# A change to a kernel

A Trainium2 kernel in Tile. Each change is traced through the code before it is run; then its result is given, and at the end why.

## The inputs

From the reference program:

~~~python
D_MODEL = 1024
BATCH = 1
SEQ = 512
DEPTH = 2
D_MIX = D_MODEL
CHUNK = 128
A_GROUPS = 4
A_WIDTH = D_MIX // 4
A_HEAD = A_WIDTH // A_GROUPS
B_GROUPS = 4
B_WIDTH = D_MIX // 4
CONV_W = 3
C_HEADS = 4
C_WIDTH = D_MIX // 2
C_HEAD = C_WIDTH // C_HEADS
ROPE_BASE = 10000.0
D_PROJ = 2 * A_WIDTH + 3 * B_WIDTH + 4 * C_WIDTH
D_FF = 2816
MACARON = 0.5
EPS = 1e-6
kernel_name = "hybrid_gmlp_shortconv_retention_macaron"
_drawn_inputs = setup_inputs
def setup_inputs(seed: int = 0) -> dict:
    key = jax.random.key(seed)
    ks = jax.random.split(key, 18)
    f32 = jnp.float32
    def w(k, shape, fan_in):
        return jax.random.normal(k, shape, f32) * (fan_in ** -0.5)
    def gain(k, shape):
        return 1.0 + 0.1 * jax.random.normal(k, shape, f32)
    return {
        "x": jax.random.normal(ks[0], (BATCH, SEQ, D_MODEL), f32),
        "ffn1_norm": gain(ks[1], (DEPTH, D_MODEL)),
        "ffn1_w_gate": w(ks[2], (DEPTH, D_MODEL, D_FF), D_MODEL),
        "ffn1_w_up": w(ks[3], (DEPTH, D_MODEL, D_FF), D_MODEL),
        "ffn1_w_down": w(ks[4], (DEPTH, D_FF, D_MODEL), D_FF),
        "mix_norm": gain(ks[5], (DEPTH, D_MODEL)),
        "w_in": w(ks[6], (DEPTH, D_MODEL, D_PROJ), D_MODEL),
        "gmlp_v_norm": gain(ks[7], (DEPTH, A_WIDTH)),
        "gmlp_w_s": w(ks[8], (DEPTH, A_GROUPS, CHUNK, CHUNK), CHUNK),
        "gmlp_b_s": 1.0 + 0.1 * jax.random.normal(ks[9], (DEPTH, A_GROUPS, CHUNK), f32),
        "conv_w": w(ks[10], (DEPTH, CONV_W, B_WIDTH), CONV_W),
        "ret_gn": gain(ks[11], (DEPTH, C_WIDTH)),
        "w_out": w(ks[12], (DEPTH, D_MIX, D_MODEL), D_MIX),
        "ffn2_norm": gain(ks[13], (DEPTH, D_MODEL)),
        "ffn2_w_gate": w(ks[14], (DEPTH, D_MODEL, D_FF), D_MODEL),
        "ffn2_w_up": w(ks[15], (DEPTH, D_MODEL, D_FF), D_MODEL),
        "ffn2_w_down": w(ks[16], (DEPTH, D_FF, D_MODEL), D_FF),
        "final_norm": gain(ks[17], (D_MODEL,)),
    }
def setup_inputs(seed=0):
    import zlib
    import numpy as np
    out = dict(_drawn_inputs(seed))
    spreads = {}
    factors = {}
    for name, (base, spread) in spreads.items():
        noise = np.random.default_rng([zlib.crc32(name.encode()), seed]).standard_normal(out[name].shape)
        drawn = base * np.exp(spread * noise) if base else spread * noise
        out[name] = __import__('jax').numpy.asarray(drawn.astype(out[name].dtype))
    for name, factor in factors.items():
        out[name] = (out[name] * factor).astype(out[name].dtype)
    return out
~~~

## The kernel

This version passes the check below.

~~~python
import math
from contextlib import ExitStack
import concourse.bass as bass
import concourse.tile as tile
from concourse import bass_utils, mybir
from concourse.masks import make_identity
from concourse._compat import with_exitstack
F32 = mybir.dt.float32
F32R = mybir.dt.float32r
AF = mybir.ActivationFunctionType
ALU = mybir.AluOpType
AX = mybir.AxisListType
P = 128
D = 1024
T = 512
DEPTH = 2
FF = 2816
KT = D // P
FT = FF // P
NCH = T // P
HEADS = 4
AG = 4
AH = 64
EPS = 1e-6
KP = KT // 2
FP = FT // 2
H = T // 2
CHUNKS = ((0, 2), (2, 4), (4, 6), (6, 8), (8, 11))
A11, A12, A22, S1, S2, S3, Z4 = range(7)
G1, GM, G2 = 0, 8, 16
GV, GN, CW = 24, 26, 30
PER = 36
NPAR = DEPTH * PER
C_COS, C_SIN, C_DEC, C_XI, C_ZETA = 0, 512, 1024, 1536, 2048
NCON = 2052
@with_exitstack
def trunk(ctx, tc, xt, w_gu1, w_dn1, w_in, w_out, w_gu2, w_dn2, w_last, par, con, wst, bst, gain, out):
    nc = tc.nc
    cpool = ctx.enter_context(tc.tile_pool(name="cpool", bufs=1))
    xpool = ctx.enter_context(tc.tile_pool(name="xpool", bufs=1))
    wpool = ctx.enter_context(tc.tile_pool(name="wpool", bufs=1))
    spool = ctx.enter_context(tc.tile_pool(name="spool", bufs=2))
    pp = ctx.enter_context(tc.tile_pool(name="pp", bufs=8, space=bass.MemoryType.PSUM))
    stage = {}
    def bank(name):
        return pp.tile([P, T], F32, tag="ps", name=name)
    def big(name, dt=F32):
        return stage["pool"].tile([P, 2 * T], dt, tag="h", name=name, bufs=11)
    uid = [0]
    def uniq(s):
        uid[0] += 1
        return f"{s}{uid[0]}"
    xp = [xpool.tile([P, 2 * T], F32, tag=f"x{m}", name=f"x{m}") for m in range(KP)]
    x = [xp[k // 2][:, (k % 2) * T : (k % 2 + 1) * T] for k in range(KT)]
    pcol = cpool.tile([P, NPAR], F32, name="pcol")
    nc.scalar.dma_start(pcol, par)
    pneg = cpool.tile([P, NPAR], F32, name="pneg")
    nc.vector.tensor_scalar(pneg, pcol, -1.0, None, ALU.mult)
    ones = cpool.tile([P, P], F32, name="ones")
    nc.vector.memset(ones, 1.0)
    mhalf = cpool.tile([P, 16], F32, name="mhalf")
    nc.vector.memset(mhalf, -0.5)
    table = cpool.tile([P, 1], F32, name="table")
    nc.scalar.copy(table, mhalf[:, 0:1])
    ident = cpool.tile([P, P], F32, name="ident")
    make_identity(nc, ident)
    def parts(hi, lo, src):
        nc.scalar.copy(hi, src)
        nc.vector.tensor_tensor(lo, src, hi.bitcast(F32), ALU.subtract)
    def load(src):
        n = src.shape[-1] * (src.shape[1] if len(src.shape) == 3 else 1)
        raw = wpool.tile([P, 1024], F32, tag="pt", name=uniq("raw"), bufs=3)
        w = wpool.tile([P, 2048], F32R, tag="w2", name=uniq("w"), bufs=3)
        to = raw[:, :n] if len(src.shape) == 2 else raw[:, :n].rearrange("p (d c) -> p d c", d=src.shape[1])
        nc.sync.dma_start(to, src)
        parts(w[:, :n], w[:, 1024 : 1024 + n], raw[:, :n])
        return w[:, :1024], w[:, 1024:]
    C = KP * P
    def fetch(src):
        raw = wpool.tile([P, 5 * C], F32, tag="rawq", name=uniq("rawq"), bufs=2)
        s3 = src.rearrange("p (n c) -> p n c", n=4)
        two = raw[:, : 4 * C].rearrange("p (n s c) -> p n s c", n=2, s=2)
        nc.sync.dma_start(two[:, :, 1, :], s3[:, 3:4, :].broadcast_to([P, 2, C]))
        nc.gpsimd.dma_start(
            two[:, :, 1, :], src.rearrange("p (n s c) -> p n s c", n=2, s=2)[:, :, 0, :], accum_op=ALU.add
        )
        nc.sync.dma_start(two[:, :, 0, :], s3[:, :2, :])
        state["fetched"] = nc.sync.dma_start(raw[:, 4 * C :], s3[:, 2, :])
        return raw
    def forms(raw):
        s = [raw[:, i * C : (i + 1) * C] for i in range(5)]
        d = wpool.tile([P, 6 * C], F32R, tag="w3", name=uniq("wd"), bufs=2)
        hi, lo = d[:, : 3 * C], d[:, 3 * C :]
        two = lambda t: t.rearrange("p (n c) -> p n c", n=2)
        parts(two(hi[:, : 2 * C]), two(lo[:, : 2 * C]), two(raw[:, : 4 * C])[:, :, :C])
        parts(hi[:, 2 * C :], lo[:, 2 * C :], s[4])
        nc.vector.tensor_tensor(s[4], s[1], s[4], ALU.add)
        a = wpool.tile([P, 2048], F32R, tag="w2", name=uniq("wa"), bufs=3)
        parts(a[:, : 2 * C], a[:, 2 * C :], raw[:, 3 * C :])
        nc.vector.tensor_tensor(s[2], s[4], s[2], ALU.add)
        b = wpool.tile([P, 2048], F32R, tag="w2", name=uniq("wb"), bufs=3)
        parts(b[:, : 2 * C], b[:, 2 * C :], raw[:, C : 3 * C])
        part = lambda t, n, i: (t[:, i * C : (i + 1) * C], t[:, (n + i) * C : (n + i + 1) * C])
        return {1: part(d, 3, 0), 2: part(d, 3, 1), 3: part(d, 3, 2), 7: part(a, 2, 0), 6: part(a, 2, 1),
                5: part(b, 2, 0), 4: part(b, 2, 1)}
    def load_plain(src):
        raw = wpool.tile([P, 5 * C], F32, tag="rawq", name=uniq("rawp"), bufs=2)
        nc.sync.dma_start(raw[:, : 4 * C], src)
        d = wpool.tile([P, 6 * C], F32R, tag="w3", name=uniq("wd"), bufs=2)
        e = wpool.tile([P, 2048], F32R, tag="w2", name=uniq("we"), bufs=3)
        parts(d[:, : 3 * C], d[:, 3 * C :], raw[:, : 3 * C])
        parts(e[:, :C], e[:, C : 2 * C], raw[:, 3 * C : 4 * C])
        part = lambda t, n, i: (t[:, i * C : (i + 1) * C], t[:, (n + i) * C : (n + i + 1) * C])
        return part(d, 3, 0), part(d, 3, 1), part(d, 3, 2), part(e, 1, 0)
    def mm3(ps, ah, al, bh, bl, first, last, **kw):
        nc.tensor.matmul(ps, lhsT=ah, rhs=bh, start=first, stop=False, **kw)
        nc.tensor.matmul(ps, lhsT=ah, rhs=bl, start=False, stop=False, **kw)
        nc.tensor.matmul(ps, lhsT=al, rhs=bh, start=False, stop=last, **kw)
    split = parts
    state = {}
    warm_ps = bank("warm")
    xf = [None] * KP
    def form(m, i):
        return xf[m][:, i * H : (i + 1) * H], xf[m][:, (7 + i) * H : (8 + i) * H]
    def xh(k):
        return xf[k // 2][:, (k % 2) * T : (k % 2 + 1) * T]
    def xl(k):
        return xf[k // 2][:, 2 * T + (k % 2) * T : 2 * T + (k % 2 + 1) * T]
    def scratch(i, name):
        if stage["tags"] is None:
            return big(uniq(name))
        if i == 2:
            return stage["pool"].tile([P, 4 * T], F32, tag="hp", name=uniq(name), bufs=4)
        return stage["pool"].tile([P, 2 * T], F32, tag=stage["tags"][i], name=uniq(name), bufs=2)
    def gained(m, k, gcol, hi, lo, c):
        g = pcol[:, gcol + 2 * m + k : gcol + 2 * m + k + 1]
        src = x[2 * m + k][:, c]
        nc.scalar.activation(hi, src, AF.Copy, scale=g)
        nc.vector.scalar_tensor_tensor(lo, src, g, hi.bitcast(F32), ALU.mult, ALU.subtract)
    def norm_pair(m, gcol, sums):
        f = xpool.tile([P, 14 * H], F32R, tag=f"xf{m}", name=uniq("xf"))
        xf[m] = f
        if not sums:
            for k in range(2):
                gained(m, k, gcol, xh(2 * m + k), xl(2 * m + k), slice(0, T))
            return
        gained(m, 0, gcol, f[:, :H], f[:, 7 * H : 8 * H], slice(0, H))
        gained(m, 1, gcol, f[:, H : 3 * H], f[:, 8 * H : 10 * H], slice(0, T))
    def norm_sums(m, gcol):
        f, k = xf[m], 2 * m
        w = scratch(1, "xw")
        v = scratch(0, "xv")[:, :T]
        g = gcol + k
        nc.scalar.activation(v, x[k + 1], AF.Copy, scale=pcol[:, g + 1 : g + 2])
        a12, a22 = v[:, :H], v[:, H:]
        s1, s2, s3, z4 = [w[:, i * H : (i + 1) * H] for i in range(4)]
        nc.vector.scalar_tensor_tensor(s1, x[k][:, H:], pcol[:, g : g + 1], a22, ALU.mult, ALU.subtract)
        nc.vector.scalar_tensor_tensor(s2, x[k][:, :H], pneg[:, g : g + 1], s1, ALU.mult, ALU.add)
        nc.vector.scalar_tensor_tensor(s3, s2, -1.0, a22, ALU.mult, ALU.subtract)
        nc.vector.tensor_tensor(z4, s2, a12, ALU.add)
        parts(f[:, 3 * H : 7 * H], f[:, 10 * H :], w)
    def squares(m):
        sq = scratch(1, "sq")
        nc.scalar.activation(sq, xp[m], AF.Square)
        if m == 0:
            state["acc"] = spool.tile([P, T], F32, tag="acc", name=uniq("acc"), bufs=1)
            nc.vector.tensor_tensor(state["acc"], sq[:, :T], sq[:, T:], ALU.add)
        else:
            for i in range(2):
                nc.vector.tensor_tensor(state["acc"], state["acc"], sq[:, i * T : (i + 1) * T], ALU.add)
    def norm_columns():
        acc = state["acc"]
        ps = bank(uniq("pss"))
        for n in range(NCH):
            nc.tensor.matmul(ps[:, n : n + 1], lhsT=acc[:, n * P : (n + 1) * P], rhs=ones[:, 0:1], start=True, stop=True)
        ms = spool.tile([P, NCH], F32, tag="ms", name=uniq("ms"))
        nc.vector.tensor_scalar(ms, ps[:, :NCH], 1.0 / D, EPS, ALU.mult, ALU.add)
        rc = spool.tile([P, NCH], F32, tag="rc", name=uniq("rc"))
        nc.gpsimd.tensor_tensor(rc, ms, mhalf[:, :NCH], ALU.pow)
        state["rc"] = rc
    def norm_rows():
        rc = state["rc"]
        pr = bank(uniq("psr"))
        dg = scratch(2, "dg")
        for n in range(NCH):
            d = dg[:, n * P : (n + 1) * P]
            nc.vector.tensor_scalar(d, ident, rc[:, n : n + 1], None, ALU.mult)
            nc.tensor.matmul(pr[:, n * P : (n + 1) * P], lhsT=ones, rhs=d, start=True, stop=True)
        rr = spool.tile([P, T], F32, tag="rr", name=uniq("rr"), bufs=1)
        nc.scalar.copy(rr, pr)
        state["rr"] = rr
    MOVING = {1: A11, 2: A12, 3: Z4, 4: A22, 5: S1, 6: S2, 7: S3}
    WHEN = {1: 0, 2: 1, 6: 3, 5: 4, 7: 6, 3: 9, 4: 12}
    def product(ps, n, w, first, pairs=range(KP)):
        hi, lo = w[n]
        for m in pairs:
            bh, bl = form(m, MOVING[n])
            c = slice(m * P, (m + 1) * P)
            one = first and m == pairs[0]
            nc.tensor.matmul(ps, lhsT=hi[:, c], rhs=bh, start=one, stop=False, skip_group_check=True)
            nc.tensor.matmul(ps, lhsT=hi[:, c], rhs=bl, start=False, stop=False, skip_group_check=True)
            nc.tensor.matmul(ps, lhsT=lo[:, c], rhs=bh, start=False, stop=m == pairs[-1], skip_group_check=True)
    def down_raw(l, w_dn, d, f0, n):
        raw = wpool.tile([P, 1024], F32, tag="pt", name=uniq("rawd"), bufs=3)
        nc.sync.dma_start(raw[:, : n * P], w_dn[l, d, :, f0 * P : (f0 + n) * P])
        return raw
    def down_parts(raw, n):
        w = wpool.tile([P, 12 * P], F32R, tag="wdn", name=uniq("wdn"), bufs=2)
        parts(w[:, : n * P], w[:, 6 * P : (6 + n) * P], raw[:, : n * P])
        return w
    def down_products(p, w, hs, first, last):
        n = len(hs)
        for f in range(n):
            hi, lo = w[:, f * P : (f + 1) * P], w[:, (6 + f) * P : (7 + f) * P]
            mm3(p, hi, lo, hs[f][0], hs[f][1], first and f == 0, last and f == n - 1)
    def block_down(p, l, w_dn, d, f0, hs, first, last):
        down_products(p, down_parts(down_raw(l, w_dn, d, f0, len(hs)), len(hs)), hs, first, last)
    def add_down(d, p):
        nc.vector.scalar_tensor_tensor(x[d], p, 0.5, x[d], ALU.mult, ALU.add)
    def gate_up(w_gu, first, others, tail, from_start=False):
        quads = [(p, j) for p in range(FP) for j in range(2)]
        steps = [(7 * q + t, 0, q, n) for q in range(len(quads)) for n, t in WHEN.items()]
        steps += [(t, 1, None, work) for t, work in others]
        steps.sort(key=lambda e: e[:2])
        live, gates, raws = {}, {}, {}
        def ahead(q):
            if q < len(quads) and q not in raws:
                raws[q] = fetch(w_gu[quads[q][0], quads[q][1]])
        def begin(q):
            p, j = quads[q]
            ahead(q)
            c = stage["pool"].tile([P, 2 * T], F32, tag="gu"[j], name=uniq("gu"[j]), bufs=2)
            live[q] = {"w": forms(raws[q]), "c": c}
            ahead(q + 1)
        def quarter(q, i):
            return live[q]["c"][:, i * H : (i + 1) * H]
        def psum(q, name):
            if name not in live[q]:
                live[q][name] = bank(uniq(name))[:, :H]
            return live[q][name]
        def matmuls(q, n, pairs=range(KP)):
            name = {1: "pa", 2: "pb", 3: "pc", 4: "pa", 5: "pc", 6: "pa", 7: "pa"}[n]
            fresh_bank = name not in live[q]
            product(psum(q, name), n, live[q]["w"], fresh_bank, pairs)
        def after(q, n):
            c11, c21, c12, c22 = [quarter(q, i) for i in range(4)]
            b = live[q]
            if n == 1:
                state["copied"] = nc.scalar.copy(c11, b["pa"])
            elif n == 2:
                nc.vector.tensor_tensor(c11, b["pb"], c11, ALU.add)
            elif n == 6:
                state["copied"] = nc.scalar.copy(c12, b["pa"])
            elif n == 5:
                state["copied"] = nc.scalar.copy(c22, b["pc"])
            elif n == 7:
                nc.vector.tensor_tensor(c22, c22, b["pa"], ALU.subtract)
            elif n == 3:
                nc.vector.tensor_tensor(c12, b["pc"], c12, ALU.subtract)
            else:
                nc.scalar.copy(c21, b["pa"])
                done(q)
        def done(q):
            p, j = quads[q]
            c = live.pop(q)["c"]
            if j == 0:
                c3 = c.rearrange("p (f t) -> p f t", f=2)
                rr = state["rr"].unsqueeze(1).broadcast_to([P, 2, T])
                nc.vector.tensor_tensor(c3, c3, rr, ALU.mult)
                nc.scalar.activation(c, c, AF.Silu)
                nc.vector.tensor_tensor(c3, c3, rr, ALU.mult)
                gates[p] = c
            else:
                nc.vector.tensor_tensor(c, c, gates.pop(p), ALU.mult)
                h = stage["pool"].tile([P, 4 * T], F32R, tag="hp", name=uniq("h"), bufs=4)
                parts(h[:, : 2 * T], h[:, 2 * T :], c)
                for i in range(2):
                    first.append((h[:, i * T : (i + 1) * T], h[:, (2 + i) * T : (3 + i) * T]))
        if from_start:
            norms = start(w_gu, live, done)
            skip = lambda q, n: q < 2
        else:
            begin(0)
            begin(1)
            for m in range(KP):
                for q in (0, 1):
                    for n in (1, 2):
                        ps = psum(q, ("pa", "pb")[n - 1])
                        hi, lo = live[q]["w"][n]
                        bh, bl = form(m, MOVING[n])
                        c = slice(m * P, (m + 1) * P)
                        mm3(ps, hi[:, c], lo[:, c], bh, bl, m == 0, m == KP - 1, skip_group_check=True)
            for q in (0, 1):
                for n in (1, 2):
                    after(q, n)
            wait = lambda: None
            norms = [wait, wait, norm_columns, wait, wait, norm_rows]
            skip = lambda q, n: q < 2 and n < 3
        for _, kind, q, n in steps:
            if kind:
                n()
                continue
            if skip(q, n):
                continue
            if q not in live:
                begin(q)
            matmuls(q, n)
            if norms:
                norms.pop(0)()
            after(q, n)
        tail()
    def start(w_gu, live, done):
        for k in range(12):
            warm = warm_ps[:, (k % 4) * P : (k % 4 + 1) * P]
            nc.tensor.matmul(warm, lhsT=ones, rhs=ones, start=True, stop=True)
        pool = stage["pool"]
        extra = pool.tile([P, 4 * T], F32R, tag="hp", name="a21", bufs=4)
        a21 = [(extra[:, m * H : (m + 1) * H], extra[:, (4 + m) * H : (5 + m) * H]) for m in range(KP)]
        weights = {}
        for m in range(KP):
            nc.sync.dma_start(xp[m], xt[:, 2 * m : 2 * m + 2, :])
            norm_pair(m, G1, True)
            gained(m, 0, G1, a21[m][0], a21[m][1], slice(H, T))
            if m == 0:
                weights[0] = load_plain(w_gu[0, 0])
        weights[1] = load_plain(w_gu[0, 1])
        for m in range(KP):
            norm_sums(m, G1)
        for j in range(2):
            b11, b21, b22, b12 = weights[j]
            ps = [bank(uniq("pg")) for _ in range(2)]
            for m in range(KP):
                c = slice(m * P, (m + 1) * P)
                kw = {"skip_group_check": True}
                for i, w in ((0, b21), (1, b22)):
                    hi, lo = xf[m][:, H : 3 * H], xf[m][:, 8 * H : 10 * H]
                    mm3(ps[i], w[0][:, c], w[1][:, c], hi, lo, m == 0, False, **kw)
                for i, w in ((0, b11), (1, b12)):
                    for t, a in ((slice(0, H), form(m, A11)), (slice(H, T), a21[m])):
                        mm3(ps[i][:, t], w[0][:, c], w[1][:, c], a[0], a[1], False, m == KP - 1, **kw)
            c = pool.tile([P, 2 * T], F32, tag="gu"[j], name=uniq("gu"[j]), bufs=2)
            for i in range(2):
                nc.scalar.copy(c[:, i * T : (i + 1) * T], ps[i])
            live[j] = {"c": c}
        for m in range(KP):
            squares(m)
        def rows():
            norm_rows()
            done(0)
            done(1)
        wait = lambda: None
        return [wait] * 5 + [norm_columns] + [wait] * 2 + [rows]
    def schedule(l, w_dn, hs):
        def run(d, p0, p1):
            p = bank(uniq("pdn"))
            block_down(p, l, w_dn, d, 2 * p0, hs[2 * p0 : 2 * p1], True, True)
            add_down(d, p)
        held = {}
        def fetch_first(d):
            with tc.issue_after(state["fetched"].ins):
                held[d] = down_raw(l, w_dn, d, 0, 2 * CHUNKS[0][1])
        def split_first(d):
            with tc.issue_after(state["copied"].ins):
                held[d] = down_parts(held[d], 2 * CHUNKS[0][1])
        def run_first(d):
            p = bank(uniq("pdn"))
            down_products(p, held.pop(d), hs[: 2 * CHUNKS[0][1]], True, True)
            add_down(d, p)
        jobs = []
        for p0, p1 in CHUNKS[:-1]:
            for d in range(KT):
                t = 14 * p1 + 10 + 3.5 * d
                if p0:
                    jobs.append((t, lambda d=d, p0=p0, p1=p1: run(d, p0, p1)))
                else:
                    jobs.append((t - 10, lambda d=d: fetch_first(d)))
                    jobs.append((t - 4, lambda d=d: split_first(d)))
                    jobs.append((t, lambda d=d: run_first(d)))
        return jobs
    def ffn(l, w_gu, w_dn, after):
        with tc.tile_pool(name=uniq("ffn"), bufs=1, reuse_waits="tile") as pool:
            stage["pool"], stage["tags"] = pool, "gu"
            hs, opened = [], {}
            p0, p1 = CHUNKS[-1]
            f0, f1, f2 = 2 * p0, 2 * p1 - 2, 2 * p1
            def open_block(d):
                opened[d] = bank(uniq("pdn"))
                block_down(opened[d], l, w_dn, d, f0, hs[f0:f1], True, False)
            others = schedule(l, w_dn, hs)
            others += [(14 * p1 + t, lambda d=d: open_block(d)) for d, t in enumerate((0, 3, 6, 7))]
            def tail():
                hi, lo = load(w_dn[l, :4, :, f1 * P : f2 * P].rearrange("d p c -> p d c"))
                for d in range(KT):
                    if d in opened:
                        for i in range(2):
                            c = slice((2 * d + i) * P, (2 * d + i + 1) * P)
                            h = hs[f1 + i]
                            mm3(opened[d], hi[:, c], lo[:, c], h[0], h[1], False, i == 1)
                    else:
                        opened[d] = bank(uniq("pdn"))
                        block_down(opened[d], l, w_dn, d, f0, hs[f0:f2], True, True)
                    add_down(d, opened[d])
                    after(d)
            gate_up(w_gu[l], hs, others, tail, l == 0 and w_gu is w_gu1)
    def last_ffn(l, w_gu, w_dn):
        pool = ctx.enter_context(tc.tile_pool(name="last", bufs=1, reuse_waits="tile"))
        stage["pool"], stage["tags"] = pool, "gu"
        xtok, hs, ps = {}, [], {}
        p0, p1 = CHUNKS[-1]
        f0, nf = 2 * p0, 2 * (p1 - p0)
        deps = spool.tile([P, 1], F32, tag="deps", name=uniq("deps"))
        nc.vector.memset(deps, D * EPS)
        def turn(s):
            pt = [bank(uniq("pxt")) for _ in range(NCH)]
            for n in range(NCH):
                for j in range(4):
                    nc.tensor.transpose(pt[n][:, j * P : (j + 1) * P], x[4 * s + j][:, n * P : (n + 1) * P], ident)
            tok = [xpool.tile([P, 2 * T], F32, tag=f"x{2 * s + j}", name=uniq("xtok")) for j in range(2)]
            for n in range(NCH):
                xtok[n, s] = tok[n // 2][:, (n % 2) * T : (n % 2 + 1) * T]
                nc.scalar.copy(xtok[n, s], pt[n])
        def part(w, f, n, s):
            hi, lo = w
            t, c = slice(n * P, (n + 1) * P), slice(s * T, (s + 1) * T)
            if (n, s) not in ps:
                ps[n, s] = bank(uniq("pdn"))
            h = hs[f0 + f]
            mm3(ps[n, s], h[0][:, t], h[1][:, t], hi[:, c], lo[:, c], f == 0, f == nf - 1)
        def whole(f):
            w = load(w_last[f0 + f])
            for n in range(NCH):
                for s in range(2):
                    part(w, f, n, s)
        def tail():
            for s in range(2):
                turn(s)
            for f in range(nf - 3):
                whole(f)
            ws = [load(w_last[f0 + f]) for f in range(nf - 3, nf)]
            gt = pool.tile([P, 2 * T], F32, tag="g", name="gn", bufs=2)
            gn = [gt[:, s * T : (s + 1) * T] for s in range(2)]
            nc.sync.dma_start(gt, gain.broadcast_to([P, D]))
            nc.vector.tensor_scalar(gt, gt, D**0.5, None, ALU.mult)
            for n in range(NCH):
                ss = spool.tile([P, 2], F32, tag="ss", name=uniq("ss"))
                ot = pool.tile([P, 2 * T], F32, tag="u", name=uniq("o"), bufs=2)
                sq = pool.tile([P, 2 * T], F32, tag="g", name=uniq("sq"), bufs=2)
                o = [ot[:, s * T : (s + 1) * T] for s in range(2)]
                for s in range(2):
                    for f in range(nf - 3, nf):
                        part(ws[f - nf + 3], f, n, s)
                    y = xtok[n, s]
                    nc.vector.scalar_tensor_tensor(y, ps[n, s], 0.5, y, ALU.mult, ALU.add)
                    nc.scalar.activation(sq[:, s * T : (s + 1) * T], y, AF.Square, accum_out=ss[:, s : s + 1])
                    nc.vector.tensor_tensor(o[s], y, gn[s], ALU.mult)
                r = spool.tile([P, 1], F32, tag="r", name=uniq("r"))
                nc.vector.scalar_tensor_tensor(r, ss[:, 0:1], ss[:, 1:2], deps, ALU.add, ALU.add)
                rf = spool.tile([P, 1], F32, tag="rf", name=uniq("rf"))
                nc.gpsimd.tensor_tensor(rf, r, mhalf[:, 0:1], ALU.pow)
                nc.scalar.activation(o[0], o[0], AF.Copy, scale=rf)
                nc.vector.tensor_scalar(o[1], o[1], rf, None, ALU.mult)
                for s in range(2):
                    nc.sync.dma_start(out[n * P : (n + 1) * P, s * T : (s + 1) * T], o[s])
        gate_up(w_gu[l], hs, schedule(l, w_dn, hs), tail)
    def mixer(l, after):
        with tc.tile_pool(name=uniq("mix"), bufs=1, reuse_waits="tile") as pool:
            stage["pool"], stage["tags"] = pool, None
            mixing(l, after)
    def mixing(l, after):
        base = l * PER
        ct = wpool.tile([P, 6 * C], F32, tag="w3", name=uniq("ct"), bufs=2)
        nc.sync.dma_start(ct[:, :NCON], con)
        side = wpool.tile([P, 6 * C], F32, tag="w3", name=uniq("side"), bufs=2)
        rt, av = side[:, : 2 * T], side[:, 2 * T : 4 * T]
        wsm = wpool.tile([P, 12 * P], F32, tag="wdn", name=uniq("ws"), bufs=2)
        ws = wsm[:, : AG * P].rearrange("p (g t) -> p g t", g=AG)
        nc.sync.dma_start(ws, wst[l])
        bs = [wsm[:, AG * P + j * P : AG * P + (j + 1) * P] for j in range(2)]
        for g in range(AG):
            nc.sync.dma_start(
                bs[g // 2][(g % 2) * AH : (g % 2 + 1) * AH, :], bst[l, g : g + 1, :].broadcast_to([AH, P])
            )
        for g in range(AG):
            nc.gpsimd.affine_select(
                out=ws[:, g, :], in_=ws[:, g, :], compare_op=ALU.is_ge, fill=0.0, base=0,
                pattern=[[1, P]], channel_multiplier=-1,
            )
        def temp(name):
            return stage["pool"].tile([P, T], F32, tag="y", name=uniq(name), bufs=2)
        def project(block, name):
            hi, lo = load(w_in[l, block])
            p = bank(uniq(name))
            for k in range(KT):
                c = slice(k * P, (k + 1) * P)
                mm3(p, hi[:, c], lo[:, c], xh(k), xl(k), k == 0, k == KT - 1)
            return p
        def project_tokens(block, name):
            ps = [bank(uniq(name)) for _ in range(NCH)]
            for j in range(4):
                hi, lo = load(w_in[l, block + j])
                for n in range(NCH):
                    t = slice(n * P, (n + 1) * P)
                    for k in (2 * j, 2 * j + 1):
                        c = slice((k % 2) * T, (k % 2 + 1) * T)
                        mm3(ps[n], xh(k)[:, t], xl(k)[:, t], hi[:, c], lo[:, c], k == 0, k == KT - 1)
            return ps
        qk = [big(uniq("q")) for _ in range(2)] + [big(uniq("k")) for _ in range(2)]
        head = lambda w, h: qk[2 * w + h // 2][:, (h % 2) * T : (h % 2 + 1) * T]
        ahead = [project(0, "pqk")]
        norm_columns()
        ahead.append(project(1, "pqk"))
        norm_rows()
        rc, rr = state["rc"], state["rr"]
        for w in range(2):
            for h in range(HEADS):
                p = ahead.pop(0) if ahead else project(4 * w + h, "pqk")
                if w == 0 and h == 0:
                    nc.vector.tensor_tensor(rt[:, :T], ct[:, C_COS : C_COS + T], rr, ALU.mult)
                    nc.vector.tensor_tensor(rt[:, T : 2 * T], ct[:, C_SIN : C_SIN + T], rr, ALU.mult)
                o = head(w, h)
                s = temp("rs")
                nc.vector.tensor_tensor(o, p, rt[:, :T], ALU.mult)
                nc.vector.tensor_tensor(s[:64, :], p[64:, :], rt[64:, T : 2 * T], ALU.mult)
                nc.vector.tensor_tensor(s[64:, :], p[:64, :], rt[:64, T : 2 * T], ALU.mult)
                nc.vector.tensor_tensor(o, o, s, ALU.add)
        vt = [big(uniq("vt")) for _ in range(2)]
        tok = lambda tiles, n: tiles[n // 2][:, (n % 2) * T : (n % 2 + 1) * T]
        for n, p in enumerate(project_tokens(8, "pv")):
            nc.scalar.activation(tok(vt, n), p, AF.Copy, scale=rc[:, n : n + 1])
        sc = [big(uniq("sc")) for _ in range(2)]
        for n in range(NCH):
            p = bank(uniq("psc"))
            t = slice(n * P, (n + 1) * P)
            for h in range(HEADS):
                nc.tensor.matmul(p[:, h * P : (h + 1) * P], lhsT=head(1, h)[:, t], rhs=head(0, h)[:, t], start=True, stop=True)
            nc.vector.tensor_tensor(tok(sc, n), p, ct[:, C_DEC : C_DEC + T], ALU.mult)
        qx = qk[:2]
        for h in range(HEADS):
            nc.vector.tensor_tensor(
                qx[h // 2][:, (h % 2) * T + P : (h % 2 + 1) * T].rearrange("p (n t) -> p n t", n=NCH - 1),
                head(0, h)[:, P:].rearrange("p (n t) -> p n t", n=NCH - 1),
                ct[:, C_XI + h * P : C_XI + (h + 1) * P].unsqueeze(1).broadcast_to([P, NCH - 1, P]),
                ALU.mult,
            )
        kz = [big(uniq("kz")) for _ in range(2)]
        for n in range(NCH - 1):
            p = bank(uniq("pkt"))
            for h in range(HEADS):
                nc.tensor.transpose(p[:, h * P : (h + 1) * P], head(1, h)[:, n * P : (n + 1) * P], ident)
            nc.vector.tensor_tensor(
                tok(kz, n).rearrange("p (h d) -> p h d", h=HEADS),
                p.rearrange("p (h d) -> p h d", h=HEADS),
                ct[:, C_ZETA : C_ZETA + HEADS].unsqueeze(2).broadcast_to([P, HEADS, P]),
                ALU.mult,
            )
        ys = [None] * KT
        hi, lo = load(w_in[l, 16])
        hi2, lo2 = load(w_in[l, 17])
        for n in range(NCH):
            p = bank(uniq("pav"))
            t = slice(n * P, (n + 1) * P)
            for k in range(KT):
                wh, wl = (hi, lo) if k < 4 else (hi2, lo2)
                c = slice((k % 4) * 256, (k % 4 + 1) * 256)
                mm3(p[:, :256], xh(k)[:, t], xl(k)[:, t], wh[:, c], wl[:, c], k == 0, k == KT - 1)
            nc.scalar.activation(av[:, n * 256 : (n + 1) * 256], p[:, :256], AF.Gelu_apprx_tanh, scale=rc[:, n : n + 1])
        st = [big(uniq("st")) for _ in range(2)]
        for n in range(NCH - 1):
            p = bank(uniq("pkv"))
            for h in range(HEADS):
                c = slice(h * P, (h + 1) * P)
                nc.tensor.matmul(p[:, c], lhsT=tok(kz, n)[:, c], rhs=tok(vt, n)[:, c], start=True, stop=True)
            if n == 0:
                nc.scalar.copy(tok(st, 0), p)
            else:
                for h in range(HEADS):
                    c = slice(h * P, (h + 1) * P)
                    gamma = math.exp(P * math.log1p(-(2.0 ** (-5 - h))))
                    nc.vector.scalar_tensor_tensor(tok(st, n)[:, c], tok(st, n - 1)[:, c], gamma, p[:, c], ALU.mult, ALU.add)
        layernorm(av, av, NCH * AG, AH)
        sg = [big(uniq("sg")) for _ in range(2)]
        for n, p in enumerate(project_tokens(12, "pg")):
            nc.scalar.activation(tok(sg, n), p, AF.Silu, scale=rc[:, n : n + 1])
        for n in range(NCH):
            p = bank(uniq("pret"))
            t = slice(n * P, (n + 1) * P)
            for h in range(HEADS):
                c = slice(h * P, (h + 1) * P)
                nc.tensor.matmul(p[:, c], lhsT=tok(sc, n)[:, c], rhs=tok(vt, n)[:, c], start=True, stop=n == 0)
                if n:
                    nc.tensor.matmul(
                        p[:, c], lhsT=qx[h // 2][:, (h % 2) * T + n * P : (h % 2) * T + (n + 1) * P],
                        rhs=tok(st, n - 1)[:, c], start=False, stop=True,
                    )
            yn = temp("yn")
            layernorm(yn, p, HEADS, P)
            nc.vector.tensor_tensor(tok(sg, n), yn, tok(sg, n), ALU.mult)
        def conv(j):
            z = big(uniq("z"))
            p = project(18 + j, "pcg")
            nc.vector.tensor_tensor(z[:, :T], p, rr, ALU.mult)
            p = project(20 + j, "pxin")
            nc.vector.tensor_tensor(z[:, :T], p, z[:, :T], ALU.mult)
            nc.vector.tensor_tensor(z[:, :T], z[:, :T], rr, ALU.mult)
            w = lambda i: pcol[:, base + CW + 2 * i + j : base + CW + 2 * i + j + 1]
            o = z[:, T:]
            nc.vector.tensor_scalar(o, z[:, :T], w(2), None, ALU.mult)
            nc.vector.scalar_tensor_tensor(o[:, 1:], z[:, : T - 1], w(1), o[:, 1:], ALU.mult, ALU.add)
            nc.vector.scalar_tensor_tensor(o[:, 2:], z[:, : T - 2], w(0), o[:, 2:], ALU.mult, ALU.add)
            nc.vector.tensor_tensor(o, o, rr, ALU.mult)
            p = project(22 + j, "pbg")
            nc.vector.tensor_tensor(o, p, o, ALU.mult)
            y = big(uniq("yb"), F32R)
            split(y[:, :T], y[:, T:], o)
            ys[2 + j] = y
        conv(0)
        psv = [bank(uniq("psv")) for _ in range(2)]
        for g in range(AG):
            for n in range(NCH):
                nc.tensor.matmul(
                    psv[g // 2][(g % 2) * AH : (g % 2 + 1) * AH, n * P : (n + 1) * P],
                    lhsT=av[:, n * 256 + g * AH : n * 256 + (g + 1) * AH], rhs=ws[:, g, :], start=True, stop=True,
                )
        sv = big(uniq("sv"))
        for j in range(2):
            nc.vector.scalar_tensor_tensor(
                sv[:, j * T : (j + 1) * T].rearrange("p (n t) -> p n t", n=NCH),
                psv[j].rearrange("p (n t) -> p n t", n=NCH),
                pcol[:, base + GV + j : base + GV + j + 1],
                bs[j].unsqueeze(1).broadcast_to([P, NCH, P]),
                ALU.mult, ALU.add,
            )
        conv(1)
        for h in range(HEADS):
            p = bank(uniq("pyt"))
            for n in range(NCH):
                nc.tensor.transpose(p[:, n * P : (n + 1) * P], tok(sg, n)[:, h * P : (h + 1) * P], ident)
            y = big(uniq("yc"), F32R)
            g = pcol[:, base + GN + h : base + GN + h + 1]
            nc.scalar.activation(y[:, :T], p, AF.Copy, scale=g)
            nc.vector.scalar_tensor_tensor(y[:, T:], p, g, y.bitcast(F32)[:, :T], ALU.mult, ALU.subtract)
            ys[4 + h] = y
        for j in range(2):
            p = project(24 + j, "pu")
            u = temp("u")
            nc.vector.tensor_tensor(u, p, rr, ALU.mult)
            nc.scalar.activation(u, u, AF.Gelu_apprx_tanh)
            b = temp("ya")
            nc.vector.tensor_tensor(b, u, sv[:, j * T : (j + 1) * T], ALU.mult)
            y = big(uniq("yu"), F32R)
            split(y[:, :T], y[:, T:], b)
            ys[j] = y
        order = [4, 5, 6, 7, 2, 3, 0, 1]
        for d in range(KT):
            hi, lo = load(w_out[l, d])
            p = bank(uniq("pout"))
            for i, k in enumerate(order):
                c = slice(k * P, (k + 1) * P)
                mm3(p, hi[:, c], lo[:, c], ys[k][:, :T], ys[k][:, T:], i == 0, i == KT - 1)
            nc.vector.tensor_tensor(x[d], x[d], p, ALU.add)
            after(d)
    def layernorm(dst, src, groups, width):
        s3 = src.rearrange("p (g d) -> p g d", g=groups)
        d3 = dst.rearrange("p (g d) -> p g d", g=groups)
        n = groups * width
        mean = spool.tile([P, groups], F32, tag="mean", name=uniq("mean"))
        nc.vector.tensor_reduce(mean, s3, AX.X, ALU.add)
        nc.vector.tensor_scalar(mean, mean, 1.0 / width, None, ALU.mult)
        nc.vector.tensor_tensor(d3, s3, mean.unsqueeze(2).broadcast_to([P, groups, width]), ALU.subtract)
        sq = big(uniq("lsq"))
        nc.scalar.activation(sq[:, :n], dst, AF.Square)
        var = spool.tile([P, groups], F32, tag="var", name=uniq("var"))
        nc.vector.tensor_reduce(var, sq[:, :n].rearrange("p (g d) -> p g d", g=groups), AX.X, ALU.add)
        nc.vector.tensor_scalar(var, var, 1.0 / width, EPS, ALU.mult, ALU.add)
        rs = spool.tile([P, groups], F32, tag="rs", name=uniq("rs"))
        nc.gpsimd.tensor_tensor(rs, var, mhalf[:, :groups], ALU.pow)
        nc.vector.tensor_tensor(d3, d3, rs.unsqueeze(2).broadcast_to([P, groups, width]), ALU.mult)
    def part_and_squares(col, sums):
        def f(d):
            if d % 2:
                norm_pair(d // 2, col, sums)
                if sums:
                    norm_sums(d // 2, col)
                squares(d // 2)
        return f
    for l in range(DEPTH):
        base = l * PER
        ffn(l, w_gu1, w_dn1, part_and_squares(base + GM, False))
        mixer(l, part_and_squares(base + G2, True))
        if l + 1 < DEPTH:
            ffn(l, w_gu2, w_dn2, part_and_squares(base + PER + G1, True))
        else:
            last_ffn(l, w_gu2, w_dn2)
def _constants(np):
    half = P // 2
    inv = (np.float32(10000.0) ** (-np.arange(half, dtype=np.float32) / np.float32(half))).astype(np.float32)
    ang = np.arange(T, dtype=np.float32)[None, :] * inv[:, None]
    cos, sin = np.cos(ang).astype(np.float32), np.sin(ang).astype(np.float32)
    con = np.zeros((P, NCON), np.float32)
    con[:, C_COS : C_COS + T] = np.concatenate([cos, cos])
    con[:, C_SIN : C_SIN + T] = np.concatenate([sin, -sin])
    log_g = np.log1p(-np.exp2(-5.0 - np.arange(HEADS, dtype=np.float64)))
    i = np.arange(P, dtype=np.float64)
    diff = i[None, :] - i[:, None]
    scale = P**-0.5
    for h in range(HEADS):
        dec = np.where(diff >= 0, np.exp(log_g[h] * np.maximum(diff, 0.0)), 0.0) * scale
        con[:, C_DEC + h * P : C_DEC + (h + 1) * P] = dec
        con[:, C_XI + h * P : C_XI + (h + 1) * P] = np.exp(log_g[h] * (i + 1.0))[None, :]
        con[:, C_ZETA + h] = np.exp(log_g[h] * (P - 1 - i)) * scale
    return con
def _layout(np, inp):
    f = lambda n: np.asarray(inp[n])
    arrays = {"xt": f("x").reshape(T, KT, P).transpose(2, 1, 0)}
    for i in (1, 2):
        gu = np.stack([f(f"ffn{i}_w_{n}") for n in ("gate", "up")], 1).reshape(DEPTH, 2, KP, 2, P, FP, 2, P)
        gu = [gu[:, :, :, j, :, :, k].transpose(0, 4, 1, 3, 2, 5) for j, k in ((0, 0), (1, 0), (1, 1), (0, 1))]
        arrays[f"w_gu{i}"] = np.stack(gu, 4).reshape(DEPTH, FP, 2, P, 2048)
        dn = f(f"ffn{i}_w_down").reshape(DEPTH, FT, P, KT, P).transpose(0, 3, 2, 1, 4)
        arrays[f"w_dn{i}"] = dn.reshape(DEPTH, KT, P, FT * P)
    arrays["w_last"] = f("ffn2_w_down")[DEPTH - 1].reshape(FT, P, D)
    arrays["gain"] = f("final_norm").reshape(1, D)
    w = f("w_in")
    cols = lambda a, n: w[:, :, a : a + n]
    wide = lambda a, n, b: cols(a, n).reshape(DEPTH, b, KT // b, P, n).transpose(0, 1, 3, 2, 4).reshape(DEPTH, b, P, 1024)
    tall = lambda a, b: cols(a, b * P).reshape(DEPTH, KT, P, b, P).transpose(0, 3, 2, 1, 4).reshape(DEPTH, b, P, 1024)
    c0 = 1280
    arrays["w_in"] = np.concatenate(
        [tall(c0, 8), wide(c0 + 1024, 512, 4), wide(c0 + 1536, 512, 4), wide(256, 256, 2),
         tall(768, 4), tall(512, 2), tall(0, 2)], 1)
    arrays["w_out"] = f("w_out").reshape(DEPTH, KT, P, KT, P).transpose(0, 3, 2, 1, 4).reshape(DEPTH, KT, P, 1024)
    per = lambda a, n: a.reshape(n, P).T
    par = []
    for l in range(DEPTH):
        par += [per(f("ffn1_norm")[l], 8), per(f("mix_norm")[l], 8), per(f("ffn2_norm")[l], 8),
                per(f("gmlp_v_norm")[l], 2), per(f("ret_gn")[l], 4), per(f("conv_w")[l], 6)]
    arrays["par"] = np.concatenate(par, 1)
    arrays["con"] = _constants(np)
    arrays["wst"] = f("gmlp_w_s").transpose(0, 3, 1, 2)
    arrays["bst"] = f("gmlp_b_s")
    return arrays
_ARGS = ["xt", "w_gu1", "w_dn1", "w_in", "w_out", "w_gu2", "w_dn2", "w_last", "par", "con", "wst", "bst", "gain"]
def kernel(**inputs):
    import numpy as np
    import concourse.bacc as bacc
    from concourse.bass_utils import run_bass_kernel_spmd as run
    nc = bacc.Bacc("TRN2", target_bir_lowering=False, num_devices=1, dynamic_dma_scratch_size=4096)
    laid = _layout(np, inputs)
    arrays, args = {}, []
    for name in _ARGS:
        a = np.ascontiguousarray(laid[name])
        arrays[f"in_{name}"] = a
        args.append(nc.dram_tensor(f"in_{name}", a.shape, mybir.dt.from_np(a.dtype), kind="ExternalInput").ap())
    args.append(nc.dram_tensor("out_0", (T, D), F32, kind="ExternalOutput").ap())
    with tile.TileContext(nc) as tc:
        trunk(tc, *args)
    r = run(nc, [arrays], core_ids=[0])
    return r.results[0]["out_0"].reshape(1, T, D)
~~~

## The check

Each version is built for the chip and then run in the instruction-level simulator with its race detector on. The run must end, and the outputs must be finite and agree with the reference within bounds. A version can fail by a data race, a semaphore race, a deadlock, NaN or inf, wrong values, a read of memory that it has not written, or a refusal by the build. The simulator fills memory that was never written with NaN and refuses most reads of bytes that still belong to an earlier tile. Tile gives a tile its slot at its first write; tiles of one tag take their slots in the order in which the code first writes them, while other ready work may be reordered; a deadlock over slots is found when the kernel is built.

## Change 1, to the kernel above

~~~diff
--- before.py
+++ after.py
@@ -62,6 +62,8 @@
     nc.vector.memset(mhalf, -0.5)
     table = cpool.tile([P, 1], F32, name="table")
     nc.scalar.copy(table, mhalf[:, 0:1])
+    ones_r = cpool.tile([P, P], F32R, name="ones_r")
+    nc.scalar.copy(ones_r, ones)
     ident = cpool.tile([P, P], F32, name="ident")
     make_identity(nc, ident)
     def parts(hi, lo, src):
@@ -126,11 +128,11 @@
         return xf[k // 2][:, (k % 2) * T : (k % 2 + 1) * T]
     def xl(k):
         return xf[k // 2][:, 2 * T + (k % 2) * T : 2 * T + (k % 2 + 1) * T]
-    def scratch(i, name):
+    def scratch(i, name, dt=F32):
         if stage["tags"] is None:
-            return big(uniq(name))
+            return big(uniq(name), dt)
         if i == 2:
-            return stage["pool"].tile([P, 4 * T], F32, tag="hp", name=uniq(name), bufs=4)
+            return stage["pool"].tile([P, 4 * T], dt, tag="hp", name=uniq(name), bufs=4)
         return stage["pool"].tile([P, 2 * T], F32, tag=stage["tags"][i], name=uniq(name), bufs=2)
     def gained(m, k, gcol, hi, lo, c):
         g = pcol[:, gcol + 2 * m + k : gcol + 2 * m + k + 1]
@@ -181,11 +183,12 @@
     def norm_rows():
         rc = state["rc"]
         pr = bank(uniq("psr"))
-        dg = scratch(2, "dg")
+        d, dg = scratch(2, "dp", F32R), scratch(2, "dg")
         for n in range(NCH):
-            d = dg[:, n * P : (n + 1) * P]
-            nc.vector.tensor_scalar(d, ident, rc[:, n : n + 1], None, ALU.mult)
-            nc.tensor.matmul(pr[:, n * P : (n + 1) * P], lhsT=ones, rhs=d, start=True, stop=True)
+            nc.vector.tensor_scalar(dg[:, n * P : (n + 1) * P], ident, rc[:, n : n + 1], None, ALU.mult)
+        parts(d[:, :T], d[:, T : 2 * T], dg[:, :T])
+        for i in range(2):
+            nc.tensor.matmul(pr, lhsT=ones_r, rhs=d[:, i * T : (i + 1) * T], start=i == 0, stop=i == 1)
         rr = spool.tile([P, T], F32, tag="rr", name=uniq("rr"), bufs=1)
         nc.scalar.copy(rr, pr)
         state["rr"] = rr
~~~

### Trace

1. The diff, hunk by hunk.
- Hunk 1 adds `ones_r`, a `[P, P]` F32R tile in `cpool`, and one ScalarE copy from `ones`.
- Hunk 2 gives `scratch` a `dt` argument, used for the `big` path (tag "h") and for `i == 2` (tag "hp").
- Hunk 3 rewrites `norm_rows`. It takes two scratch tiles, `dp` (F32R) and `dg` (F32), fills `dg[:, :512]` with four diagonals, splits them with `parts` into `d[:, :512]` and `d[:, 512:1024]`, and replaces four 128-column fp32 matmuls by two 512-column F32R matmuls into bank `pr`.

2. Is `ones_r` written before it is read, and legally? `nc.vector.memset(ones, 1.0)` stands above `nc.scalar.copy(ones_r, ones)`. The two engines differ, but both touch the tile `ones`, so Tile orders them. The copy reads fp32 SBUF and writes an F32R tile, the form in which `parts` writes `hi`. The value 1.0 survives any mantissa rounding. The only reader is `lhsT=ones_r`, under that same name. `ones` stays in use in `norm_columns` and in the warm-up matmuls.

3. Does the extra 512 bytes per partition fit? This pool set is close to full, so it is added up.
- `cpool`: 288 + 288 + 512 + 64 + 32 + 512 + 512 = 2208.
- `xpool`: 4 × 4096 + 4 × 14336 = 73728.
- `wpool`: "pt" 12288, "w2" 24576, "rawq" 20480, "w3" 24576, "wdn" 12288, together 94208.
- `spool`: "acc" 2048, "rr" 2048, six small tags at 2 × 32 (ms, rc, deps, ss, r, rf) = 384, and mean, var and rs at 2 × 64 each = 384, together 4864.
- Stage pool of an FFN: "g" and "u" 16384, "hp" 4 × 8192 = 32768, together 49152. Of the mixer: "h" 11 × 4096 = 45056 plus "y" 4096, again 49152.

The sum is 2208 + 73728 + 94208 + 4864 + 49152 = 224160. The Trainium skill's SBUF page gives 224 KiB active per partition, 229376 bytes, less the DMA descriptor scratch. Here `dynamic_dma_scratch_size=4096` sets that scratch, which leaves 225280. Spare: 1120 bytes. It fits on the printed lines. Any small constants the builder keeps, or temporaries inside `make_identity`, are not printed; they would have to exceed 1120 bytes to matter.

4. Does `dt` disturb other callers? `scratch(1, ...)` and `scratch(0, ...)` leave it at F32, so `xw`, `xv` and `sq` are as they were. The last return ignores `dt`, but only `i` of 0 or 1 reaches it with tags "gu". Both F32 and F32R tiles have 4 bytes per element, so slot sizes of "h" and "hp" do not change.

5. Are the new slices in range and written? Through "hp" both tiles have 2048 columns; through `big` both have 1024. `d[:, T : 2 * T]` ends at 1024, inside either. For n = 0, 1, 2, 3 the writes to `dg` cover 0–127, 128–255, 256–383 and 384–511, so `dg[:, :T]` is wholly written before `parts` reads it. `parts` writes `d[:, 0:512]` on ScalarE, then `d[:, 512:1024]` on VectorE as `src - hi`. Matmul i = 0 reads the first half, i = 1 the second. Columns beyond are never read.

6. Could two "hp" tiles at once starve the four slots? First writes run `dg`, then `dp`, whatever the order of the `tile()` calls. In an ordinary FFN the remaining steps are t = 3, 4, 6, 9 (q 0), 10, 11 (q 1), 12 (q 0), and so on. `norms` has six entries, so `norm_rows` runs at t = 11, before `done(0)` at 12 and the first `h` at t = 19. Slots: `dg`, `dp`, `h0`, `h1`; then `h2` needs the slot of `dg`, whose last reader is `parts`, and `h3` that of `dp`, whose last reader is the second matmul. Neither depends on any `h`, and both come earlier in the code.

7. The first FFN also holds `extra` (a21) in "hp". Nine entries in `norms`: the steps are t = 14, 15, 17, 18, 20, 21, 22, 23, 24, so `rows` runs at t = 24, before `done(2)` at 26. Slots: a21, `dg`, `dp`, then `h0` from `done(1)` inside `rows`. All four are taken. `h1` comes from `done(3)` at t = 33 and takes the slot of a21 or `dg`. The a21 matmuls for j = 0 and j = 1 precede the steps loop, so the slot is freed without waiting for `h1`. Then `h2` and `h3` take the next two, and `h4` waits on the first chunk's down products, whose operands are only `h0` to `h3`. No cycle. `last_ffn` follows step 6.

8. In the mixer, can eleven "h" slots run out? `qk` is created early but first written after `norm_rows`, so the order is `dg`, `dp`, four `qk`, two `vt`, two `sc`: ten. `kz` 0 is the eleventh and `kz` 1 takes a released slot. `dg` and `dp` are released by `parts` and by matmuls that need only `ones_r` and `pr`. After that the live set is what it was without the change, and nothing later in the tag holds `dp` back.

9. PSUM: is the accumulation sound? `pr` is `[P, T]` fp32, 2048 bytes, one bank. Matmul 0 has `start=True` over all 512 columns, matmul 1 has `start=False` over the same columns. Per the Trainium skill's PSUM page, the first clears the bits and overwrites, the second adds where bits are set. The tile owns its bank, so no other group's start can clear it. The copy `nc.scalar.copy(rr, pr)` reads after the second write by Tile's dependency. The tile is still one "ps" slot.

10. Are the values right? Column n·128 + j of `dg` holds `rc[j, n]` in partition j and zeros elsewhere. Ones transposed times that gives `rc[j, n]` in every output partition, the layout the four matmuls gave. With `hi` rounded and `lo` the residual, the products with 1.0 are `hi + lo`. Even if `lo` is rounded again, the relative error is that of a residual of a residual. Operand dtypes are F32R on both sides, 128 stationary columns and 512 moving, as in `mm3`.

11. Weighing: no fault was met. The riskiest access is the second "hp" tile in the first FFN, where a21, `dg`, `dp` and `h0` fill all four slots; it is closed by `mm3(ps[i][:, t], ..., a[0], a[1], ...)`, which ends a21 before `h1` is due. The thin point otherwise is the 1120 spare bytes. The forecast is that this version builds and agrees with the reference.

Verdict before the run: it passes the check (chance of passing: 90 in 100).

### Result

The version passed the check. It also gave the right result on a Trainium2 chip.

## Why change 1 passed

A near version deadlocked:

~~~text
DeadlockException: Deadlock detected!
Tile dg51_536 (needed by I-537, InstTensorScalarPtr from kernel.py::188) is waiting for a slot of tag 'u' of pool 'ffn1' (bufs=2); all of that tag's slots are held by u25_343, u40_454.
Tile wd69_724 (needed by I-725, InstTensorCopy from kernel.py::70) is waiting for a slot of tag 'w3' of pool 'wpool' (bufs=2); all of that tag's slots are held by wd41_455, wd57_600.
Tile rawd78_815 (needed by I-816, InstDMACopy from kernel.py::209) is waiting for a slot of tag 'pt' of pool 'wpool' (bufs=3); all of that tag's slots are held by rawd62_632, rawd64_674, rawd74_756.
[cut]
~~~

From that version to this one:

~~~diff
--- before.py
+++ after.py
@@ -184,8 +184,7 @@
         rc = state["rc"]
         pr = bank(uniq("psr"))
-        dg = scratch(1, "dg")
+        d, dg = scratch(2, "dp", F32R), scratch(2, "dg")
         for n in range(NCH):
             nc.vector.tensor_scalar(dg[:, n * P : (n + 1) * P], ident, rc[:, n : n + 1], None, ALU.mult)
-        d = scratch(2, "dp", F32R)
         parts(d[:, :T], d[:, T : 2 * T], dg[:, :T])
         for i in range(2):
~~~

The riskiest place was the slot for `dg` in the first FFN. There `rows` is the ninth entry of `norms` and runs at t = 24. At t = 21 `begin(3)` has already created the second "u" tile and `after(3, 1)` has first written it, which gives it its slot, and the tile of quad 1 lives until `done(1)`, which `rows` calls after `norm_rows()`.

In the near version `dg = scratch(1, "dg")` asked for tag "u". The message shows `dg51_536` waiting while `u25_343` and `u40_454` hold both slots; counting the `uniq` calls gives `u25` to quad 1 and `u40` to quad 3. `done(1)` needs the gate from `done(0)`, which needs `state["rr"]`, which comes from `norm_rows`, which needs `dg`: a cycle. The "w3" and "pt" waits are likely knock-on.

This version's `d, dg = scratch(2, "dp", F32R), scratch(2, "dg")` takes both from "hp", with `bufs=4`. There `extra`, `dg`, `dp` and the h tile written in `done(1)` fill exactly four slots, and no holder waits on `rr` before `dg` is written. Moving `d` up is not what matters, since a slot is given at first write. The rule (a slot is freed only after its tile's last access) comes from the code and the message.

The trace in hindsight. The forecast was right, and step 7 decided it: nine `norms` entries put `rows` at t = 24, and "hp" has room for a21, `dg`, `dp` and `h0`.

Step 7 has one slip: "whose operands are only `h0` to `h3`". `CHUNKS[0]` is (0, 2), so `hs[:4]` is read, and each h tile gives two entries: the tiles are `h0` and `h1`. The conclusion stands.

Recounted and right: 224160 bytes with 1120 spare, t = 11 in the ordinary FFN, ten "h" tiles before `kz`. The doubt over unprinted constants in step 3 is settled: it built. The pass and the chip run also settle the values of step 10.

To carry over. When a scratch tile moves between pool tags, list which tiles hold that tag's slots at its first write, at the trip where it is really called, and, if they hold all of them, check that some holder's release does not depend on the scratch tile's own result.
